# A change to a kernel

A Trainium2 kernel in raw Bass. Each change is traced through the code before it is run; then its result is given, and at the end why.

## The inputs

From the reference program:

~~~python
D_MODEL = 1024
BATCH = 1
SEQ = 256
DEPTH = 2
GRID_W = 64
CTX_LEN = 256
RET_HEADS = 4
RET_DK = 128
RET_DV = 256
RET_CHUNK = 128
RET_GAMMA_EXP0 = 5
NA_HEADS = 8
NA_DH = 64
NA_KH_MAX = 8
NA_KW = 16
FOU_GROUPS = 4
FOU_DG = 128
N_BRANCH = 3
D_FF = 2816
ROPE_BASE = 10000.0
LN_EPS = 1e-6
RET_QK_W = RET_HEADS * RET_DK
RET_V_W = RET_HEADS * RET_DV
NA_W = NA_HEADS * NA_DH
FOU_W = FOU_GROUPS * FOU_DG
SPLIT_SIZES = (RET_QK_W, RET_QK_W, RET_V_W, RET_V_W, NA_W, NA_W, NA_W, FOU_W, N_BRANCH * D_MODEL)
SPLIT_POINTS = tuple(sum(SPLIT_SIZES[:i + 1]) for i in range(len(SPLIT_SIZES) - 1))
D_IN = sum(SPLIT_SIZES)
DEEPNORM_ALPHA = (2 * DEPTH) ** 0.25
DEEPNORM_BETA = (8 * DEPTH) ** -0.25
kernel_name = 'hybrid_retention_natten_fnet_prefix_trunk'
~~~

The reference program's inputs, by name, type and shape:

~~~text
x: float32 [1, 256, 1024]
c: float32 [1, 1024]
ctx: float32 [1, 256, 1024]
c_ctx: float32 [1024]
ada_w: float32 [2, 1024, 9216]
ada_b: float32 [2, 9216]
ln_w: float32 [2, 3, 1024]
ln_b: float32 [2, 3, 1024]
ffa_w1: float32 [2, 1024, 2816]
ffa_w3: float32 [2, 1024, 2816]
ffa_w2: float32 [2, 2816, 1024]
mix_w_in: float32 [2, 1024, 8192]
ret_decay_logit: float32 [2, 2, 4]
ret_gn_w: float32 [2, 1024]
ret_gn_b: float32 [2, 1024]
ret_w_out: float32 [2, 1024, 1024]
na_rpb: float32 [2, 8, 15, 31]
na_w_out: float32 [2, 512, 1024]
fou_w_out: float32 [2, 512, 1024]
mix_w_o: float32 [2, 1024, 1024]
ffb_w1: float32 [2, 1024, 2816]
ffb_w3: float32 [2, 1024, 2816]
ffb_w2: float32 [2, 2816, 1024]
~~~

## The kernel

This version passes the check below. Parts that the changes do not touch are left out, as marked.

~~~python
import itertools
from contextlib import ExitStack
import concourse.bass as bass
from concourse import mybir
F32 = mybir.dt.float32
F32R = mybir.dt.float32r
ALU = mybir.AluOpType
ACT = mybir.ActivationFunctionType
AXX = mybir.AxisListType.X
P = 128
D = 1024
KD = D // P
SEQ = CTX = 256
TOK = SEQ + CTX
NT = TOK // P
LT = SEQ // P
DEPTH = 2
FF = 2816
# ... lines 19 to 24 stand in the diff
NH, DH = 8, 64
FG = 4
RPB_R, RPB_C = 15, 31
TAB = 128
QC, WC = 16, 32
NQ = GRID_W // QC
WIN = tuple(min(max(QC * j - 8, 0), GRID_W - WC) for j in range(NQ))
LOCAL = WC * ROWS
EPS = 1e-6
ALPHA = float((2 * DEPTH) ** 0.25)
C_RQ, C_RK, C_RV, C_RG = 0, 512, 1024, 2048
C_NQ, C_NK, C_NV, C_FU, C_GT = 3072, 3584, 4096, 4608, 5120
RING = 4
TAIL = RING
UN = 1024
SUBS = 3 * DEPTH
AR = 2
HEAD = 7
FFN_ADA = (0,) * HEAD + (2, 2, 2, 2, 0) * 3 + (0,) * HEAD
GATE_STEP = (12, 12)
LAST_ADA = (1,) * KD + (0,) * (KF - KD)
N_FIRST = KD
def ffn_steps(i):
    if i == SUBS - 1:
        return [(p, 0, SEQ) for p in range(KF)]
    return ([(p, 0, SEQ) for p in range(HEAD)] + [(p, 0, TOK) for p in range(HEAD, KF)] +
            [(p, SEQ, TOK) for p in range(HEAD)])
SWAP_AT = (9, 10, 14, 15, 16, 17, 18, 19)
ROPE_AT = (10, 11, 15, 16, 17, 18, 19, 19)
def ret_steps(l):
    first = [(r, 0, SEQ) for r in (*range(KD), *range(12, 16), *range(8, 12))]
    return first + [(r, SEQ, TOK) for r in ((*range(KD), *range(12, 16)) if l < DEPTH - 1 else ())] + [(r, SEQ, TOK) for r in range(8, 12)]
def ret_slots(l):
    out, j = [], 0
    for n, (r, lo, hi) in enumerate(ret_steps(l)):
        out.append(("unit", n, r, lo, hi))
        for _ in range(ROPE_AT.count(n)):
            out.append(("rope", j, ret_steps(l)[KD + j][0] - KD))
            j += 1
    return out
def plan():
# ... lines 66 to 71 left out
    for l in range(DEPTH):
# ... lines 73 to 77 left out
        put(("fu", l), 4)
# ... lines 79 to 86 left out
def trunk(nc, io, out):
# ... lines 88 to 90 left out
    with ctx:
        def sem(name):
            return ctx.enter_context(nc.semaphore(name))
        def sb(name, shape, dt=F32, scope=ctx):
            return scope.enter_context(nc.sbuf_tensor(name, shape, dt))
        ps = ctx.enter_context(nc.psum_tensor("ps", [P, 8, 512], F32))
# ... lines 97 to 124 left out
        acc = sb("acc", [P, 2, D])
        gateB = sb("gateB", [P, 2, D])
        gbias = sb("gbias", [P, D])
        crow = gbias[0:KD, 0:2 * P].rearrange("k (a p) -> k a p", a=2)
        class Scope(ExitStack):
            tag = ""
        with Scope() as s:
            lnw, lnb = sb("lnw", [P, D], scope=s), sb("lnb", [P, D], scope=s)
            tA, tB = sb("tA", [P, 2, D], scope=s), sb("tB", [P, 2, D], scope=s)
            adarow = tA[0:72, 1, 0:2 * P].rearrange("p (l c) -> p l c", l=DEPTH)
            pad = tA[0:NH * RPB_R, 0, 0:DEPTH * TAB].rearrange("p (l c) -> p l c", l=DEPTH)
        with Scope() as s:
            acch = sb("acch", [P, 2, D], F32R, scope=s)
            sb("before_accl", [P, 2, D], scope=s)
            accl = sb("accl", [P, 2, D], F32R, scope=s)
        with Scope() as s:
            rv = sb("rv", [P, NT, RH * DV], scope=s)
            dist = sb("dist", [P, 4, 2, SEQ], scope=s)
        with Scope() as s:
            fu = sb("fu", [P, FG, TOK], scope=s)
            fA = sb("fA", [P, 2, 2, 2 * P], scope=s)
            ft = sb("ft", [P, 2, SEQ], scope=s)
            fq = sb("fq", [P, 2, FN], scope=s)
        with Scope() as s:
            nk = sb("nk", [P, 4, TOK], scope=s)
            nv = sb("nv", [P, NQ + LT, 4 * P], scope=s)
        with Scope() as s:
            oh = sb("oh", [P, KD, TOK], F32R, scope=s)
            sg = sb("sg", [P, 3, TOK], scope=s)
        sb("low", [P, 6, D])
        with Scope() as ffn:
            g = sb("g", [P, KF, TOK], scope=ffn)
            sgf = sb("sgf", [P, 2, TOK], scope=ffn)
            stage_f = (sb("stage_h_f", [P, TAIL, SEQ], F32R, scope=ffn), sb("stage_l_f", [P, TAIL, SEQ], F32R, scope=ffn))
        with Scope() as mix:
            rgz = sb("rgz", [P, KD, TOK], scope=mix)
            with Scope() as s:
                kq = sb("kq", [P, 8, TOK], scope=s)
                dec = sb("dec", [P, 2, 4, SEQ], scope=s)
                dec2 = sb("dec2", [P, 2, SEQ], scope=s)
# ... lines 165 to 171 stand in the diff
                wo_x = sb("wo_x", [P, RING, 2, UN], F32R, scope=s)
            fh = sb("fh", [P, FG, TOK], F32R, scope=mix)
            fl = sb("fl", [P, FG, TOK], F32R, scope=mix)
            with Scope() as s:
                nq = sb("nq", [P, 2, NH // 2, NQ, P], scope=s)
            ah = sb("ah", [P, FG, TOK], F32R, scope=mix)
            al = sb("al", [P, FG, TOK], F32R, scope=mix)
            with Scope() as s:
                bias = sb("bias", [P, 4, ROWS, NQ * WC], scope=s)
                prob = sb("prob", [P, 4, TOK], scope=s)
                probT = sb("probT", [P, 2, TOK], scope=s)
            with Scope() as s:
                ol = sb("ol", [P, KD, TOK], F32R, scope=s)
        tab = nc.dram_tensor("rpb_table", [DEPTH, NH * RPB_R, QC, NQ * WC], F32).ap()
        loaded = [sem(f"loaded{i}") for i in range(RING)]
        w_rounded, w_split, unit_done = sem("w_rounded"), sem("w_split"), sem("unit_done")
        c_in, ident_in, const_in, pad_zero, pad_in, tab_in, dist_in, dft_in, adab_in = [
            sem(n) for n in ("c_in", "ident_in", "const_in", "pad_zero", "pad_in", "tab_in", "dist_in", "dft_in", "adab_in")]
        x_in, ctx_in, tables_set, c_turned, c_sig, c_silu = [sem(n) for n in ("x_in", "ctx_in", "tables_set", "c_turned", "c_sig", "c_silu")]
        scale_copied, shift_turned, shift_taken, shift_ctx = [sem(n) for n in ("scale_copied", "shift_turned", "shift_taken", "shift_ctx")]
        lg_abs, lg_exp, lg_ready = sem("lg_abs"), sem("lg_exp"), sem("lg_ready")
        ada_loaded = [sem(f"ada_loaded{i}") for i in range(AR)]
        ada_step, adab_turned, adab_copied, adab_ready = [sem(n) for n in ("ada_step", "adab_turned", "adab_copied", "adab_ready")]
        acc_hi, acc_lo, mean_ready = sem("acc_hi"), sem("acc_lo"), sem("mean_ready")
        gbias_in, first_mm, ada_mm, mod_taken, gate_ready, mods_ready = [sem(n) for n in ("gbias_in", "first_mm", "ada_mm", "mod_taken", "gate_ready", "mods_ready")]
        y_tile, ln_in, post_stat, post_rstd, x_ready = [sem(n) for n in ("y_tile", "ln_in", "post_stat", "post_rstd", "x_ready")]
        pre_stat, pre_rstd, pre_norm, h_turned, h_mod, h_hi, h_lo = [
            sem(n) for n in ("pre_stat", "pre_rstd", "pre_norm", "h_turned", "h_mod", "h_hi", "h_lo")]
        k_hi, k_lo, h_mod_act = sem("k_hi"), sem("k_lo"), sem("h_mod_act")
        y_half, h_mod_vec, slot_free = sem("y_half"), sem("h_mod_vec"), sem("slot_free")
        ff_sig, ff_gate, ff_mul = sem("ff_sig"), sem("ff_gate"), sem("ff_mul")
        stage_hi, stage_lo = sem("stage_hi"), sem("stage_lo")
        in_copied, rv_copied, nv_copied = sem("in_copied"), sem("rv_copied"), sem("nv_copied")
        rg_sig, rg_silu = sem("rg_sig"), sem("rg_silu")
        rope_swapped, rope_done = sem("rope_swapped"), sem("rope_done")
# ... lines 207 to 213 stand in the diff
            sem(n) for n in ("n_score", "n_max", "n_exp", "n_norm", "n_turn", "n_turnc", "n_out", "n_hi", "n_lo")]
        o_hi, o_lo = sem("o_hi"), sem("o_lo")
        g_sig, g_sum = sem("g_sig"), sem("g_sum")
        dve_step, pool_step = sem("dve_step"), sem("pool_step")
        stored = sem("stored")
        def tiles(i):
            return NT if i < SUBS - 2 else LT
        def htiles(i):
            return NT if i < SUBS - 1 else LT
        def post0(i):
            return sum(tiles(j) for j in range(i))
        def pre0(i):
            return sum(htiles(j) for j in range(i))
        def both(i):
            return tiles(i) == NT
        VEC_TILES = [(0, 1), (2, 1), (5, 1)]
        EDGE = (0, SUBS - 1)
        K_HALF = KD // 2
        def edge_halves(i, t):
            return LT * EDGE.index(i) + t + 1
        def act_modulated(i, t):
            return sum((j, k) not in VEC_TILES for j in range(i + 1) for k in range(htiles(j)) if (j, k) <= (i, t))
        def vec_modulated(i, t):
            return VEC_TILES.index((i, t)) + 1
        def eps_vec(which, i, t):
            return (i >= SUBS - 2 and t < LT) if which == 0 else (i, t) in VEC_TILES
        def y_tiles(i):
            return i + (1 if i > 1 else 0)
        def wo_late(u):
            for l in range(DEPTH):
                j = u - AT["wo", l] - RING
                if 0 <= j < RING:
                    return j
            return None
        def w_home(u):
            j = wo_late(u)
            if j is None:
                return wh[:, u % RING], wl[:, u % RING]
            j = (j + 2) % RING
# ... lines 253 to 287 left out
        f_items = [[(gr, s) for gr in range(FG) for s in range(2 if l < DEPTH - 1 else 1)] for l in range(DEPTH)]
# ... lines 289 to 292 left out
        f0 = [0, len(f_items[0])]
# ... lines 294 to 346 left out
        def _(sp):
# ... lines 348 to 407 left out
            def mixer(l):
# ... lines 409 to 416 left out
                for j in range(4):
                    unit(AT["fu", l] + j, rows(win, C_FU + j * P, P))
# ... lines 419 to 460 left out
        def _(act):
            A = nc.scalar
            def rounded(u):
# ... lines 464 to 468 left out
                A.activation(w_home(u)[0], raw[:, s, :], ACT.Copy).then_inc(w_rounded, 1)
            def normalise(i, t):
# ... lines 471 to 473 left out
                A.activation(tB[:, t % 2], x[:, t], ACT.Identity, scale=mv[:, 1, t, 2:3],
                             bias=mv[:, 1, t, 3:4]).then_inc(pre_norm, 1)
            def modulated(i, t, ks):
# ... lines 477 to 483 left out
                for k in ks:
                    ins = A.activation(tB[:, t % 2, k * P:(k + 1) * P], y[:, k], ACT.Identity, scale=modT[:, i % 2, 1, k, s:s + 1],
# ... lines 486 to 492 left out
            def high_half(i, t, half, done):
                ks = slice(half * K_HALF, (half + 1) * K_HALF)
                A.activation(hh[:, ks, t * P:(t + 1) * P], tB[:, t % 2].rearrange("p (k n) -> p k n", k=KD)[:, ks],
                             ACT.Copy).then_inc(done, 1)
            def high(i, t):
                if (i, t) in VEC_TILES:
                    act.wait_ge(h_mod_vec, vec_modulated(i, t))
                A.activation(hh[:, :, t * P:(t + 1) * P], tB[:, t % 2].rearrange("p (k n) -> p k n", k=KD),
                             ACT.Copy).then_inc(h_hi, 1)
            def stage(i, u, src, n, q):
# ... lines 503 to 512 left out
                A.activation(sh_[:, q % slots(i)], src[:, k0, half * SEQ:(half + 1) * SEQ], ACT.Copy).then_inc(stage_hi, 1)
# ... lines 514 to 527 left out
            def begin(i, u):
# ... lines 529 to 532 left out
                if i == 0:
                    normalise(i, 0)
                    act.wait_ge(unit_done, N_FIRST)
                    A.copy(gateB[0:2, 0], ps[0:2, 0:2].rearrange("p a n -> p (a n)")).then_inc(scale_copied, 1)
# ... lines 537 to 570 left out
            def ffn(i):
                u, m = AT["w13", i], ff0(i)
                B, steps = in_banks(i), ffn_steps(i)
                for q, (p, lo, hi) in enumerate(steps):
# ... lines 575 to 582 left out
                    A.activation(sgf[:, j, lo:hi], ps[:, B[2 * j], lo:hi], ACT.Sigmoid).then_inc(ff_sig, 1)
# ... lines 584 to 587 left out
                    if q == GATE_STEP[i + 1 < SUBS] - 1:
                        if i == 0:
                            A.activation(meanr[:], mean256[:], ACT.Copy).then_inc(mean_ready, 1)
                        for st in range(streams(i)):
                            act.wait_ge(ada_step, ada_ops[ada0(i) + KD] - streams(i) + st + 1)
                            A.activation(acch[:, st], acc[:, st], ACT.Copy).then_inc(acc_hi, 1)
                    rounded(v + 5)
                down(i, AT["w2", i], g, KF)
            def tables(q):
# ... lines 597 to 603 left out
                elif q == HEAD + 7 + DEPTH:
                    act.wait_ge(const_in, 16 * N_CONST)
                    A.activation(small[:, 0], lgt[:], ACT.Abs).then_inc(lg_abs, 1)
                    act.wait_ge(lg_abs, 1)
                    A.activation(small[:, 1], small[:, 0], ACT.Exp, scale=-1.0).then_inc(lg_exp, 1)
# ... lines 609 to 616 left out
            def decay(l, h):
# ... lines 618 to 621 left out
                A.activation(dec[:, h % 2, 0:2], dec[:, h % 2, 0:2], ACT.Exp)
                A.activation(dec2[:], dist[:, 2], ACT.Exp, scale=small[:, 5, f:f + 1])
                A.activation(dec[:, h % 2, 2:4], dist[:, 3], ACT.Exp, scale=small[:, 5, b:b + 1]).then_inc(dec_exp, 1)
            def retention(l):
# ... lines 626 to 629 left out
                for t, (h, s) in enumerate(items):
# ... lines 631 to 636 left out
                    A.activation(rq2[:, t % 2], y, ACT.Square).then_inc(r_sq, 1)
                    A.copy(kq[:, h::4, s * SEQ:(s + 1) * SEQ], y).then_inc(r_raw, 1)
            def exponent(l, t):
# ... lines 640 to 644 left out
                A.activation(prob[:, t % 4, 0:n], ps[:, SCORE_BANKS[t % 3], 0:n], ACT.Exp, bias=nmax[:, t % 3, 1:2],
                             accum_out=nmax[:, t % 3, 2:3]).then_inc(n_exp, 1)
            def attention(l, N):
                items, b = n_items[l], n0[l]
                def high(grp):
                    act.wait_ge(n_out, b + NQ * (grp + 1))
                    for a in range(2):
                        y, o = out_blocks(ps[:, 4 + grp % 2], (ah,), items[NQ * grp], a)
                        ins = A.copy(o[0], y)
                    ins.then_inc(n_hi, 1)
                for t in range(len(items) + 5):
                    if 3 <= t < len(items) + 3:
# ... lines 657 to 662 left out
                        A.copy(o[:, :, ::-1] if items[v][1] == 0 else o, y).then_inc(n_turnc, 1)
# ... lines 664 to 667 left out
                    if t == len(items):
                        act.wait_ge(n_score, b + len(items))
                        A.copy(oh[:, 0:4, 0:N], rgz[:, 0:4, 0:N]).then_inc(o_hi, 1)
                    if t == len(items) + 4:
                        act.wait_ge(n_out, b + len(items))
                        for p in (4, 6):
                            A.copy(oh[:, p:p + 2, 0:N], rgz[:, p:p + 2, 0:N]).then_inc(o_hi, 1)
# ... lines 675 to 677 left out
            def rope_swap(l, j):
                n, quarter = KD + j, DK // 4
                t, to = kq[:, ret_steps(l)[n][0] - KD, 0:SEQ], rp[:, j % 2, j // 2]
                act.wait_ge(in_copied, 4 + in0[l] + n + 1)
                for a in range(4):
                    b = a ^ 1
                    ins = A.copy(to[a * quarter:(a + 1) * quarter], t[b * quarter:(b + 1) * quarter])
                ins.then_inc(rope_swapped, 1)
            def mixer(l):
                i, N = 3 * l + 1, mid(l)
                u = AT["ret_in", l]
                for j in range(RET[l]):
                    rounded(u + 4 + j)
                    if j in SWAP_AT:
                        rope_swap(l, SWAP_AT.index(j))
                    if j == 6:
                        normalise(i, 2)
                    if j == 7:
                        modulate(i, 2)
                    if j == 8:
                        normalise(i, 3)
                    if j == 12:
                        modulate(i, 3)
                act.wait_ge(h_lo, pre0(i + 1))
                act.dma_start(dist[:], io["k_dist"]).then_inc(dist_in, 16)
                act.dma_start(dft_d[:], io["k_dft_d"]).then_inc(dft_in, 16)
                act.dma_start(dft_n[:], io["k_dft_n"]).then_inc(dft_in, 16)
                for p in range(4):
                    act.wait_ge(in_copied, 4 + in0[l] + max(n for n, (r, a, b) in enumerate(ret_steps(l)) if r // 2 == p) + 1)
                    if p == 0:
                        act.wait_ge(rope_done, 8 * (l + 1))
                    if p >= 2:
                        act.wait_ge(rg_silu, 4 * l + p - 1)
                    A.activation(rp[:, p % 2].rearrange("p a n -> p (a n)").rearrange("p (a n) -> p a n", a=2)[:, :, 0:N],
                                 rgz[:, 2 * p:2 * p + 2, 0:N], ACT.Sigmoid).then_inc(rg_sig, 1)
                act.wait_ge(lg_ready, 1)
                decay(l, 0)
                u = AT["rv", l]
                for k in range(KD):
                    rounded(u + 4 + k)
                retention(l)
# ... lines 719 to 734 stand in the diff
                    load_bias(act, l, h)
                for j in range(8):
                    rounded(u + 4 + j)
                    if j >= 4:
                        act.wait_ge(unit_done, u + j + 1)
                        for a in range(2):
                            p0 = DH * a
                            o, y = nq[p0:p0 + DH, :, j - 4, :, DH * a:DH * a + DH], ps[p0:p0 + DH, j - 4]
                            ins = A.activation(o[:, 0].rearrange("p j (r c) -> p j c r", r=ROWS)[:, :, ::-1, ::-1],
                                               y[:, 0:SEQ].rearrange("p (j c r) -> p j c r", c=QC, r=ROWS), ACT.Copy, scale=DH ** -0.5)
                            if N > SEQ:
                                ins = A.activation(o[:, 1].rearrange("p j (r c) -> p j c r", r=ROWS),
                                                   y[:, SEQ:N].rearrange("p (j c r) -> p j c r", c=QC, r=ROWS), ACT.Copy, scale=DH ** -0.5)
                        ins.then_inc(nq_copied, 1)
                u = AT["nv", l]
                for t in range(NT):
                    act.wait_ge(*((nv_tile, (NT - 1) * l + t + 1) if t < NT - 1 else (unit_done, u + 4)))
                    A.copy(nv[:, (0, NQ - 1, NQ, NQ + 1)[t]], ps[:, t]).then_inc(nv_copied, 1)
                    if t == 1:
                        act.wait_ge(nv_copied, NT * l + 2)
                        for j, src, p0, p1, q0 in NV_PARTS:
                            act.dma_start(nv[q0:q0 + p1 - p0, j], nv[p0:p1, src]).then_inc(nv_window, 16)
                    if t == LT:
                        for v in range(AHEAD):
                            exponent(l, v)
                attention(l, N)
                u = AT["merge", l]
                def gate(v, mm, w):
                    act.wait_ge(unit_done, v + 2 * w + 1)
                    act.wait_ge(g_sum, 40 * l + 5 * mm + 2 * w + 1)
                    A.activation(sg[:, w, 0:N], ps[:, (0 if mm else 7, 2, 5)[w], 0:N], ACT.Sigmoid).then_inc(g_sig, 1)
                for mm in range(KD):
                    v = u + 5 * mm
                    rounded(v + 4)
                    gate(v, mm, 0)
                    rounded(v + 5)
                    rounded(v + 6)
                    gate(v, mm, 1)
                    if mm == KD - 1:
# ... lines 774 to 786 left out
            A.activation(c2s, ps[:, 5, 0:2 * KD].rearrange("p (a k) -> p a k", a=2), ACT.Sigmoid).then_inc(c_sig, 1)
# ... lines 788 to 860 left out
        def _(dve):
# ... lines 862 to 897 left out
            def take_mods(s, w, bank, scale):
# ... lines 899 to 902 left out
                V.scalar_tensor_tensor(out=modT[:, s % 2, w, :, 0:ns], in0=y[:, :, 0:ns], scalar=scale, in1=b, op0=ALU.mult,
# ... lines 904 to 1297 left out
            def mixer(l):
# ... lines 1299 to 1306 left out
                    bank = B[n % 4]
                    if n == 0:
                        residual(i, 3)
                    if n == 2:
                        front(i, 2)
                    if n == 5:
                        front(i, 3)
                    if n == 10:
                        rest(i, 2)
                    if n == 14:
                        rest(i, 3)
                    split(u + n + 4)
                    dst = rgz[:, r, lo:hi] if r < KD else kq[:, r - KD, lo:hi]
                    dve.wait_ge(unit_done, u + n + 1)
                    V.tensor_copy(dst, ps[:, bank, lo:hi]).then_inc(in_copied, 1)
                for p in range(4):
                    dve.wait_ge(rg_sig, 4 * l + p + 1)
                    w = rgz[:, 2 * p:2 * p + 2, 0:N]
                    V.tensor_tensor(w, w, rp[:, p % 2].rearrange("p a n -> p (a n)").rearrange("p (a n) -> p a n", a=2)[:, :, 0:N],
                                    ALU.mult).then_inc(rg_silu, 1)
                decays(l)
                u = AT["rv", l]
                for k in range(KD - TAIL):
                    split(u + 4 + k)
                for t in range(NT):
                    if t == NT - 1:
                        probs(l, 0)
                    if t < NT - 1:
                        dve.wait_ge(rv_tile, (NT - 1) * l + t + 1)
                    else:
                        dve.wait_ge(unit_done, u + KD)
                    y = ps[:, 2 * t:2 * t + 2].rearrange("p a n -> p (a n)").rearrange("p (h n) -> p h n", h=RH)
                    m = vmean[:, t % 2]
                    link(V.tensor_reduce(m, y, AXX, ALU.add))
                    link(V.tensor_scalar(m, m, 1.0 / DV, None, ALU.mult))
                    V.tensor_tensor(rv[:, t].rearrange("p (h n) -> p h n", h=RH), y,
                                    m.unsqueeze(2).broadcast_to([P, RH, DV]), ALU.subtract).then_inc(rv_copied, 1)
                retention(l)
                for j in range(4):
                    split(AT["fu", l] + 4 + j)
                    copy_in(fu[:, j, 0:N], AT["fu", l] + j, j)
                for t in range(len(f_items[l]) + 2):
                    if t < len(f_items[l]):
# ... lines 1350 to 1356 stand in the diff
                        if v >= 2:
                            dve.wait_ge(f_lo, f0[l] + v - 1)
                        even, odd = ps[:, 6 + v % 2, 0:FN], fq[:, v % 2]
                        V.tensor_tensor(ft[:, v % 2, 0:FN], even, odd, ALU.add)
                        V.tensor_tensor(ft[:, v % 2, FN:SEQ], even[:, MIRROR], odd[:, MIRROR], ALU.subtract).then_inc(f_sum, 1)
                    if t >= 2:
                        gr, s = f_items[l][t - 2]
                        dve.wait_ge(f_hi, f0[l] + t - 1)
                        V.tensor_tensor(fl[:, gr, s * SEQ:(s + 1) * SEQ], ft[:, t % 2],
                                        f(fh[:, gr, s * SEQ:(s + 1) * SEQ]), ALU.subtract).then_inc(f_lo, 1)
                u = AT["na_in", l]
                for j in range(4):
                    split(u + j + 4)
                    copy_in(nk[:, j], u + j, j)
                    ada(i, j)
                if both(i):
                    for j in range(4):
                        split(u + 4 + j + 4)
                        ada(i, 4 + j)
                else:
                    for j in range(4):
                        split(u + 4 + j + 4)
                    for j in range(4):
                        ada(i, 4 + j)
                for st in range(streams(i)):
                    take_gates(i, st, (6 - 2 * st, 7 - 2 * st))
                for t in range(AHEAD):
                    maximum(l, t)
                for n in range(KD, MERGE_ADA):
                    ada(i, n)
                attention(l, N)
                u = AT["merge", l]
                for mm in range(KD):
                    v, q = u + 5 * mm, 5 + 40 * l + 5 * mm
                    z = rgz[:, mm, 0:N]
                    def gated(w, out, bank, uu):
                        dve.wait_ge(g_sig, 3 + 24 * l + 3 * mm + w + 1)
                        dve.wait_ge(unit_done, v + uu)
                        V.tensor_tensor(out, sg[:, w, 0:N], ps[:, bank, 0:N], ALU.mult).then_inc(g_sum, 1)
                    split(v + 4)
# ... lines 1397 to 1433 left out
        def _(pe):
            T = nc.tensor
            def three(out, a, b, start, stop):
                T.matmul(out, a[0], b[0], start=start, stop=False)
                T.matmul(out, a[0], b[1], start=False, stop=False)
                return T.matmul(out, a[1], b[0], start=False, stop=stop)
            def ready(u):
                pe.wait_ge(w_split, u + 1)
            def keep_busy(bank, wide, narrow=0):
                for n in (512,) * wide + (256,) * narrow:
                    T.matmul(ps[:, bank, 0:n], ident[:], ident[:].unsqueeze(1).broadcast_to([P, n // P, P]), start=True, stop=True)
# ... lines 1445 to 1458 left out
            def edge_unit(i, u, bank, n):
# ... lines 1460 to 1462 left out
                for kt in range(KD):
# ... lines 1464 to 1466 left out
                    T.matmul(ps[:, bank, 0:n], w, hh[:, kt, 0:n], start=kt == 0, stop=False)
                    T.matmul(ps[:, bank, 0:n], w, hl[:, kt, 0:n], start=False, stop=False)
                ready(u)
                for kt in range(KD):
                    ins = T.matmul(ps[:, bank, 0:n], wl[:, s, kt * P:(kt + 1) * P], hh[:, kt, 0:n], start=False, stop=kt == KD - 1)
                ins.then_inc(unit_done, 1)
            def first(u):
                s = u % RING
                pe.wait_ge(loaded[s], 16 * (u // RING + 1))
                for h in range(2):
                    ins = T.matmul(ps[0:2, h, :], c2[:, :, u], raw[:, s, h * 512:(h + 1) * 512], start=u == 0, stop=u == KD - 1)
                ins.then_inc(unit_done, 1)
            def shift_turn(st):
# ... lines 1480 to 1482 left out
                for k in range(KD):
                    ins = T.transpose(ps[:, 6 + k // 4, (k % 4) * P:(k % 4 + 1) * P], acc[:, st, k * P:(k + 1) * P], ident[:])
                ins.then_inc(shift_turned, 1)
            def ada_gates(i, st, banks):
                pe.wait_ge(ada_step, ada_ops[ada0(i) + KD])
                for h in range(2):
                    T.matmul(ps[:, banks[h], :], mean256[:], acc[:, st, h * 512:(h + 1) * 512], start=True, stop=True).then_inc(ada_mm, 1)
            def split_gates(i, st, banks):
                pe.wait_ge(mean_ready, 1)
                pe.wait_ge(acc_lo, acc_splits(i) + st + 1)
                for h in range(2):
                    w = slice(h * 512, (h + 1) * 512)
                    T.matmul(ps[:, banks[h], :], meanr[:], acch[:, st, w], start=True, stop=False)
                    T.matmul(ps[:, banks[h], :], meanr[:], accl[:, st, w], start=False, stop=True).then_inc(ada_mm, 1)
            def ada_mods(i, w, bank):
                pe.wait_ge(ada_step, ada_ops[ada0(i) + (w + (2 if i >= 0 else 1)) * KD])
                for k in range(KD):
                    for st in range(htiles(i + 1) // LT):
                        c = 2 * (w * KD + k) + st
                        ins = T.matmul(ps[:, bank, c:c + 1], acc[:, st, k * P:(k + 1) * P], mean256[:, 0:1], start=True, stop=True)
                ins.then_inc(ada_mm, 1)
            def ada_turns(i, w):
                pe.wait_ge(ada_step, ada_ops[ada0(i) + (w + 2) * KD])
                for st in range(htiles(i + 1) // LT):
                    for k in range(KD):
                        ins = T.transpose(ps[:, free_bank(i, st) + k // 4, (k % 4) * P:(k % 4 + 1) * P], acc[:, st, k * P:(k + 1) * P], ident[:])
                ins.then_inc(ada_mm, 1)
            def mixer_turn(i, w, st):
# ... lines 1511 to 1515 left out
                for k in range(KD):
                    ins = T.transpose(ps[:, b0 + k // 4, (k % 4) * P:(k % 4 + 1) * P], acc[:, st, k * P:(k + 1) * P], ident[:])
                ins.then_inc(ada_mm, 1)
            def turn(i, t):
                b = h_bank(i, t)
                pe.wait_ge(pre_norm, pre0(i) + t + 1)
                for k in range(KD):
                    ins = T.transpose(ps[:, b + k // 4, (k % 4) * P:(k % 4 + 1) * P], tB[:, t % 2, k * P:(k + 1) * P], ident[:])
# ... lines 1524 to 1674 left out
            def ret_scores(l, t):
# ... lines 1676 to 1679 left out
                for j, kt in enumerate(range(NT) if s == 0 else range(LT, NT)):
                    ins = T.matmul(ps[:, 2 * (t % 2) + j // 2, (j % 2) * SEQ:(j % 2 + 1) * SEQ],
# ... lines 1682 to 1684 left out
            def retention(l):
                items, b = r_items[l], r0[l]
                def values(t):
# ... lines 1688 to 1692 left out
                    for a in range(2):
                        for j, kt in enumerate(kts):
# ... lines 1695 to 1697 left out
                            ins = T.matmul(ps[:, 4 + t % 2, a * SEQ:(a + 1) * SEQ], rv[:, kt, c:c + P], rp[:, t % 2, j],
                                           start=j == 0, stop=j == len(kts) - 1)
                    ins.then_inc(r_out, 1)
                def variance(t):
# ... lines 1702 to 1704 left out
                    for q in range(LT):
                        for a in range(2):
                            ins = T.matmul(ps[:, 6, q:q + 1], rq2[:, t % 2, a, q * P:(q + 1) * P], mean256[:, 0:1],
                                           start=a == 0, stop=a == 1)
                    ins.then_inc(r_var, 1)
                def spread(t):
# ... lines 1711 to 1713 left out
                    for q in range(LT):
                        ins = T.matmul(ps[:, 7, q * P:(q + 1) * P], rve[:, t % 4, q:q + 1].broadcast_to([P, P]), ident[:],
# ... lines 1716 to 1731 left out
                form_a(AT["fu", l], 0, (hh, hl), mid(l))
# ... lines 1733 to 1735 left out
                form_a(AT["fu", l] + 1, 1, (hh, hl), mid(l))
                spread(last)
            def scores(l, t):
# ... lines 1739 to 1743 left out
                if s == 0:
                    q = nq[:, 0, pr, j]
                    T.matmul(bank[:, 0:LOCAL], q, nk[:, pr, ROWS * WIN[j]:ROWS * WIN[j] + LOCAL], start=True, stop=True)
                    T.matmul(bank[:, LOCAL:LOCAL + CTX], q, nk[:, pr, SEQ:TOK], start=True, stop=True).then_inc(n_score, 1)
                else:
                    T.matmul(bank[:, 0:CTX], nq[:, 1, pr, j], nk[:, pr, SEQ:TOK], start=True, stop=True).then_inc(n_score, 1)
            def attention(l):
                items, b = n_items[l], n0[l]
                def turned(t):
# ... lines 1753 to 1755 left out
                    for j in range(key_n(items[t]) // P):
                        w = slice(j * P, (j + 1) * P)
                        ins = T.transpose(ps[:, 2 + t % 2, w], prob[:, t % 4, w], ident[:])
                    ins.then_inc(n_turn, 1)
                def values(t):
# ... lines 1761 to 1768 left out
                    for m, kt in enumerate(kts):
                        ins = T.matmul(ps[:, 4 + grp % 2, j * P:(j + 1) * P], nv[:, kt, pr * P:(pr + 1) * P], probT[:, t % 2, m * P:(m + 1) * P],
# ... lines 1771 to 1781 left out
                    if t >= 4:
                        values(t - 4)
            def mixer(l):
                i, N, src = 3 * l + 1, mid(l), (hh, hl)
                c0 = in0[l] + 1
                def inputs(u, idx, n, j0=0):
                    for j in range(j0, 4):
                        pe.wait_ge(in_copied, c0 + idx + j)
                        form_a(u + j, j, src, n)
                u = AT["ret_in", l]
                B = in_banks(i)
                pe.wait_ge(h_lo, pre0(i) + LT)
                for n, (r, lo, hi) in enumerate(ret_steps(l)):
                    if n >= 4:
                        pe.wait_ge(in_copied, c0 + 3 + n - 3)
                    if n == X_UNITS:
                        pe.wait_ge(h_lo, pre0(i + 1))
                    form_a(u + n, B[n % 4], src, hi, n0=lo)
                    if n == 7:
                        turn(i, 2)
                    if n == 11:
                        turn(i, 3)
                def rv_banks(t):
                    if t in (0, 3):
                        pe.wait_ge(in_copied, c0 + 3 + RET[l])
                def nv_banks(t):
                    pe.wait_ge(nq_copied, 4 * l + t + 1)
                def first_scores():
                    pe.wait_ge(rv_copied, NT * l + 1)
                    pe.wait_ge(rope_done, 8 * (l + 1))
                    ret_scores(l, 0)
                token_form(AT["rv", l], KD, D, rv_tile, (1, 2, 0, 3), rv_banks, {NT - 2: first_scores})
                retention(l)
                for j in range(2, 4):
                    pe.wait_ge(in_copied, c0 + RET[l] + j)
                    form_a(AT["fu", l] + j, j, src, N)
                pe.wait_ge(r_fin, r0[l] + len(r_items[l]))
                for t in range(len(f_items[l]) + 1):
                    if t < len(f_items[l]):
                        gr, s = f_items[l][t]
# ... lines 1822 to 1832 stand in the diff
                        form_a(AT["na_in", l], 0, src, TOK)
# ... lines 1834 to 1839 stand in the diff
                            for a in range(2):
                                ins = T.matmul(ps[:, 6 + v % 2, part * FN:(part + 1) * FN], fA[:, v % 2, a, part * P:(part + 1) * P],
                                               dft_n[:, a, part, :], start=a == 0, stop=a == 1)
                        ins.then_inc(f_two, 1)
                u = AT["na_in", l]
                pe.wait_ge(in_copied, c0 + 3 + RET[l] + 4)
                inputs(u, RET[l] + 4, TOK, 1)
                inputs(u + 4, RET[l] + 8, N)
                pe.wait_ge(f_lo, f0[l] + len(f_items[l]))
                def attention_ahead():
                    if both(i):
                        ada_gates(i, 1, (4, 5))
                    pe.wait_ge(nq_zero, 2 * l + 2)
                    pe.wait_ge(nv_copied, NT * l + 2)
                    for t in range(AHEAD):
                        scores(l, t)
                token_form(AT["nv", l], 4, 512, nv_tile, range(NT), nv_banks, {1: lambda: ada_gates(i, 0, (6, 7)), LT: attention_ahead})
                pe.wait_ge(gate_ready, gate_halves(i + 1))
                attention(l)
                u = AT["merge", l]
                for mm in range(KD):
                    v, sgn, smn = u + 5 * mm, 24 * l + 3 * mm, 40 * l + 5 * mm
                    pe.wait_ge(g_sig, sgn + 1)
                    if mm:
                        form_a(v, 0, src, N)
                    pe.wait_ge(g_sum, smn + 1)
                    form_a(v + 1, 1, (oh, ol), N, src_at={0: (o_lo, 3 * l + 1), 4: (o_lo, 3 * l + 2), 6: (o_lo, 3 * l + 3)} if mm == 0 else {})
                    pe.wait_ge(g_sig, sgn + 2)
                    form_a(v + 2, 2, src, N)
                    if mm == 3:
                        mixer_turn(i, 0, 0)
                    pe.wait_ge(g_sum, smn + 4)
                    if mm == 0:
                        pe.wait_ge(n_lo, g0[l] + groups[l])
                    form_a(v + 3, 3, (ah, al), N, kts=4, last=False, view=by_token)
                    form_a(v + 3, 4, (fh, fl), N, kts=4, row=4)
                    pe.wait_ge(g_sig, sgn + 3)
                    form_a(v + 4, 5, src, N)
                    if mm == 3 and htiles(i + 1) == NT:
                        mixer_turn(i, 0, 1)
# ... lines 1880 to 1882 left out
            for a in range(2):
                T.transpose(ps[:, 5, a * KD:(a + 1) * KD], crow[:, a], ident[0:KD, 0:KD]).then_inc(c_turned, 1)
            pe.wait_ge(c_silu, 1)
            for u in range(N_FIRST):
                first(u)
                if u == RING - 1:
                    pe.wait_ge(adab_in, 16 * DEPTH)
                    for l in range(DEPTH):
                        T.transpose(ps[:, 6, l * 72:(l + 1) * 72], adarow[:, l, :], ident[0:72, 0:72]).then_inc(adab_turned, 1)
                if u in (5, 6):
                    turn(0, u - 5)
            pe.wait_ge(adab_copied, 1)
            shift_turn(0)
            pe.wait_ge(scale_copied, 1)
            for k in range(KD):
                c = 2 * (KD + k)
                ins = T.transpose(ps[:, 0, c:c + 2], gateB[0:2, 0, k * P:(k + 1) * P], ident[0:2, 0:2])
            ins.then_inc(first_mm, 1)
            shift_turn(1)
            keep_busy(1, 5)
            pe.sem_inc(ada_mm, 1)
            pe.wait_ge(mods_ready, 2)
            for l in range(DEPTH):
                ffn(3 * l)
                mixer(l)
                ffn(3 * l + 2)
def constants():
    import numpy as np
    f32 = np.float32
    k = {"k_ident": np.eye(P, dtype=f32)}
    C, S = np.zeros((P, SEQ), f32), np.zeros((P, SEQ), f32)
    pos = np.arange(SEQ) % ROWS * GRID_W + np.arange(SEQ) // ROWS
    q = DK // 4
    freq = (f32(10000.0) ** (-np.arange(q, dtype=f32) / f32(q))).astype(f32)
    for half, p in enumerate((pos // GRID_W, pos % GRID_W)):
        ang = p.astype(f32)[None, :] * freq[:, None]
        for a in range(2):
            rows = slice(half * 2 * q + a * q, half * 2 * q + (a + 1) * q)
            C[rows], S[rows] = np.cos(ang), np.sin(ang)
        S[half * 2 * q:half * 2 * q + q] *= -1
# ... lines 1923 to 1929 stand in the diff
    both = np.stack([np.cos(ang) * s, -np.sin(ang) * s], 1).astype(f32)
    k["k_dft_n"] = np.ascontiguousarray(both[:, :, 0:FN].reshape(2, P, 2, FN).transpose(1, 0, 2, 3))
    tile = np.arange(NQ)
    cq = QC * tile[None] + QC - 1 - (np.arange(P) % QC)[:, None]
    first = np.clip(cq - 8, 0, GRID_W - 16)[:, :, None]
    ck = (np.array(WIN)[:, None] + np.arange(WC)[None])[None]
    inside = (ck >= first) & (ck < first + 16)
    k["k_wmask"] = np.where(inside, 0, -1e30).astype(f32).reshape(P, NQ * WC)
    key = pos.reshape(2, P).T[:, :, None].astype(f32)
    qry = pos.astype(f32)[None, None, :]
    k["k_dist"] = np.ascontiguousarray(np.stack([np.maximum(qry - key, 0), np.maximum(key - qry, 0),
                                                 qry + CTX - key, SEQ - qry + key], 1).astype(f32))
    return k
_INS = ['x', 'c', 'ctx', 'c_ctx', 'ada_w', 'ada_b', 'ln_w', 'ln_b', 'ffa_w1', 'ffa_w3', 'ffa_w2', 'mix_w_in',
        'ret_decay_logit', 'ret_gn_w', 'ret_gn_b', 'ret_w_out', 'na_rpb', 'mix_w_o',
        'ffb_w1', 'ffb_w3', 'ffb_w2']
def kernel(**inputs):
    import numpy as np
    import concourse.bacc as bacc
    from concourse.bass_utils import run_bass_kernel_spmd
    nc = bacc.Bacc("TRN2", target_bir_lowering=False, num_devices=1, dynamic_dma_scratch_size=512)
    arrays, io = {}, {}
    both = [("na_fou_w_out", np.concatenate([inputs["na_w_out"], inputs["fou_w_out"]], axis=1))]
    for name, a in [(n, inputs[n]) for n in _INS] + both + list(constants().items()):
        a = np.ascontiguousarray(a)
        arrays[f"in_{name}"] = a
        io[name] = nc.dram_tensor(f"in_{name}", a.shape, mybir.dt.from_np(a.dtype), kind="ExternalInput").ap()
    out = nc.dram_tensor("out_0", (1, SEQ, D), F32, kind="ExternalOutput").ap()
    trunk(nc, io, out)
    r = run_bass_kernel_spmd(nc, [arrays], core_ids=[0])
    return r.results[0]["out_0"]
~~~

## The check

Each version is built for the chip and then run in the instruction-level simulator with its race detector on. The run must end, and the outputs must be finite and agree with the reference within bounds. A version can fail by a data race, a semaphore race, a deadlock, NaN or inf, wrong values, a read of memory that it has not written, or a refusal by the build. The simulator fills memory that was never written with NaN and refuses most reads of bytes that still belong to an earlier tile. The race detector takes semaphore waits and drains, with what follows from them, as order. Queue order serves between TensorE's matmuls and transposes, except in the row-tile case below; on another engine it does not order a compute instruction's write after an earlier compute instruction's read, whatever the distance. It also counts as data races, when nothing orders them, two engines on one PSUM bank and 32-partition quadrant, reads included; two matmuls from different row tiles of one tiling mode into one bank and quadrant; and two Pool instructions in which different Q7 cores both read or both write the same 16 partitions, the cores being counted from each operand's start partition. A wait on an engine's compute instruction covers its earlier compute instructions. Most reads of SBUF or PSUM bytes last written under another tensor's name are refused, padding included.

## Change 1, to the kernel above

~~~diff
--- before.py
+++ after.py
@@ -19,6 +19,7 @@
 KF = FF // P
 GRID_W = 64
 ROWS = SEQ // GRID_W
+FH = P // 2
 FN = SEQ // 2 + 2
 MIRROR = slice(FN - 1, 3, -1)
 RH, DK, DV = 4, 128, 256
@@ -165,7 +166,7 @@
                 rp = sb("rp", [P, 2, 4, SEQ], scope=s)
                 rq2 = sb("rq2", [P, 2, 2, SEQ], scope=s)
                 sb("before_dft", [P, 768], scope=s)
-                dft_d = sb("dft_d", [P, 2 * P], scope=s)
+                dft_d = sb("dft_d", [P, P], scope=s)
                 dft_n = sb("dft_n", [P, 2, 2, FN], scope=s)
             with Scope() as s:
                 stage_m = (sb("stage_h_m", [P, KD, SEQ], F32R, scope=s), sb("stage_l_m", [P, KD, SEQ], F32R, scope=s))
@@ -207,7 +208,7 @@
         dec_arg, dec_exp, dec_ready = sem("dec_arg"), sem("dec_exp"), sem("dec_ready")
         rv_tile, nv_tile, r_score, r_prob, r_out, r_sq, r_raw, r_var, r_vare, r_rstd, r_spread, r_taken, r_fin = [
             sem(n) for n in ("rv_tile", "nv_tile", "r_score", "r_prob", "r_out", "r_sq", "r_raw", "r_var", "r_vare", "r_rstd", "r_spread", "r_taken", "r_fin")]
-        f_one, f_onec, f_two, f_odd, f_sum, f_hi, f_lo = [sem(n) for n in ("f_one", "f_onec", "f_two", "f_odd", "f_sum", "f_hi", "f_lo")]
+        f_one, f_zero, f_onec, f_ones, f_two, f_odd, f_sum, f_hi, f_lo = [sem(n) for n in ("f_one", "f_zero", "f_onec", "f_ones", "f_two", "f_odd", "f_sum", "f_hi", "f_lo")]
         bias_in = [sem(f"bias_in{i}") for i in range(4)]
         bias_masked, nq_zero, nv_window, nq_copied = [sem(n) for n in ("bias_masked", "nq_zero", "nv_window", "nq_copied")]
         n_score, n_max, n_exp, n_norm, n_turn, n_turnc, n_out, n_hi, n_lo = [
@@ -719,16 +720,24 @@
                 u = AT["fu", l]
                 for j in range(4):
                     rounded(u + 4 + j)
-                for t in range(len(f_items[l]) + 1):
+                for t in range(len(f_items[l]) + 2):
                     if t < len(f_items[l]):
-                        act.wait_ge(f_two, f0[l] + t + 1)
+                        act.wait_ge(f_one, f0[l] + t + 1)
                         if t >= 2:
-                            act.wait_ge(f_sum, f0[l] + t - 1)
-                        A.copy(fq[:, t % 2], ps[:, 6 + t % 2, FN:2 * FN]).then_inc(f_odd, 1)
-                    if t >= 1:
-                        gr, s = f_items[l][t - 1]
-                        act.wait_ge(f_sum, f0[l] + t)
-                        A.copy(fh[:, gr, s * SEQ:(s + 1) * SEQ], ft[:, (t - 1) % 2]).then_inc(f_hi, 1)
+                            act.wait_ge(f_two, f0[l] + t - 1)
+                        y = ps[:, 4 + t % 2, 0:2 * P].rearrange("p (a n) -> p a n", a=2)
+                        A.copy(fA[:, t % 2, :, P + 1:P + FH], y[:, :, FH + 1:P])
+                        A.activation(fA[:, t % 2, :, P + FH + 1:2 * P], y[:, :, P - 1:FH:-1], ACT.Copy, scale=-1.0).then_inc(f_ones, 1)
+                    if 1 <= t < len(f_items[l]) + 1:
+                        v = t - 1
+                        act.wait_ge(f_two, f0[l] + v + 1)
+                        if v >= 2:
+                            act.wait_ge(f_sum, f0[l] + v - 1)
+                        A.copy(fq[:, v % 2], ps[:, 6 + v % 2, FN:2 * FN]).then_inc(f_odd, 1)
+                    if t >= 2:
+                        gr, s = f_items[l][t - 2]
+                        act.wait_ge(f_sum, f0[l] + t - 1)
+                        A.copy(fh[:, gr, s * SEQ:(s + 1) * SEQ], ft[:, t % 2]).then_inc(f_hi, 1)
                 u = AT["na_in", l]
                 act.wait_ge(r_fin, r0[l] + len(r_items[l]))
                 for h in range(4):
@@ -1350,7 +1359,11 @@
                         dve.wait_ge(f_one, f0[l] + t + 1)
                         if t >= 2:
                             dve.wait_ge(f_two, f0[l] + t - 1)
-                        V.tensor_copy(fA[:, t % 2], ps[:, 4 + t % 2].rearrange("p (a n) -> p a n", a=2)).then_inc(f_onec, 1)
+                        if t == 0:
+                            V.memset(fA[:, :, :, P:2 * P:FH], 0.0).then_inc(f_zero, 1)
+                        y = ps[:, 4 + t % 2, 0:2 * P].rearrange("p (a n) -> p a n", a=2)
+                        V.tensor_copy(fA[:, t % 2, :, 0:FH + 1], y[:, :, 0:FH + 1])
+                        V.tensor_copy(fA[:, t % 2, :, FH + 1:P], y[:, :, FH - 1:0:-1]).then_inc(f_onec, 1)
                     if 1 <= t < len(f_items[l]) + 1:
                         v = t - 1
                         dve.wait_ge(f_odd, f0[l] + v + 1)
@@ -1822,11 +1835,12 @@
                         pe.wait_ge(in_copied, c0 + 3 + RET[l] + gr + 1)
                         if t >= 2:
                             pe.wait_ge(f_onec, f0[l] + t - 1)
+                            pe.wait_ge(f_ones, f0[l] + t - 1)
                         else:
                             pe.wait_ge(dft_in, 32 * (l + 1))
                         for a in range(2):
                             c = s * SEQ + a * P
-                            ins = T.matmul(ps[:, 4 + t % 2, a * SEQ:(a + 1) * SEQ], fu[:, gr, c:c + P], dft_d[:], start=True, stop=True)
+                            ins = T.matmul(ps[:, 4 + t % 2, a * P:(a + 1) * P], fu[:, gr, c:c + P], dft_d[:], start=True, stop=True)
                         ins.then_inc(f_one, 1)
                     if t == 1:
                         pe.wait_ge(in_copied, c0 + 3 + RET[l] + 1)
@@ -1834,6 +1848,9 @@
                     if t >= 1:
                         v = t - 1
                         pe.wait_ge(f_onec, f0[l] + v + 1)
+                        pe.wait_ge(f_ones, f0[l] + v + 1)
+                        if v == 0:
+                            pe.wait_ge(f_zero, l + 1)
                         if v >= 2:
                             pe.wait_ge(f_sum, f0[l] + v - 1)
                         for part in range(2):
@@ -1923,7 +1940,7 @@
     k["k_rope_c"], k["k_rope_s"] = C, S
     d = np.arange(P)
     ang = 2 * np.pi * (np.outer(d, d) % P) / P
-    k["k_dft_d"] = np.concatenate([np.cos(ang), np.sin(ang)], 1).astype(f32)
+    k["k_dft_d"] = np.concatenate([np.cos(ang)[:, 0:FH + 1], np.sin(ang)[:, 1:FH]], 1).astype(f32)
     n = pos
     ang = 2 * np.pi * (np.outer(n, n) % SEQ) / SEQ
     s = 1 / np.sqrt(SEQ * P)
~~~

### Trace

1. Hunks in diff order.
   - `FH = P // 2` adds the constant 64.
   - `dft_d` shrinks from [P, 256] to [P, 128], so `dft_n` starts 512 bytes lower.
   - Semaphores `f_zero` and `f_ones` are added.
   - The ScalarE Fourier loop grows to `len + 2` trips. It gains two reads of bank `4 + t % 2` into `fA` and moves the `fh` copy to item t-2.
   - VectorE replaces one full `fA` copy by a memset and two copies of the cosine half.
   - TensorE stage one writes 128 columns per `a`, 256 in all, into bank `4 + t % 2`, and waits on `f_ones`.
   - TensorE stage two waits on `f_ones` and `f_zero`.
   - `k_dft_d` holds 65 cosine columns and 63 sine columns.

2. Does the packing agree with the unpacking? `np.cos(ang)[:, 0:FH + 1]` gives columns 0..64, and `np.sin(ang)[:, 1:FH]` gives columns 65..127 for k = 1..63. The total is 128, which matches `dft_d`.
   - Cosine: `fA[..., 0:65]` takes y[0..64]. `fA[..., 65:128]` takes `y[:, :, FH - 1:0:-1]`, which is 63..1. Element k gets y[128-k], as cos(128-k) = cos(k) requires.
   - Sine: `fA[..., 129:192]` takes y[65..127]. `fA[..., 193:256]` takes y[127..65] times -1. For k = 65 that is -y[127], which is -sin(63), as required.
   - Zeros: `P:2*P:FH` is 128 and 192, which are sin(0) and sin(64).

   Each source and destination run has 65 or 63 elements on both sides. All 256 columns of both slots are written, so neither stale bytes nor wrong values follow from the packing.

3. Are the operands legal? ScalarE and VectorE read fp32 PSUM and write fp32 SBUF, which the Trainium skill's PSUM page allows. The negative step is in a free dimension. The memset is [P, 2, 2, 2] in SBUF. The matmul output of 128 fp32 columns at 0 or 128 fits one 2 KiB bank. Nothing here calls for a refusal.

4. Does the moved `dft_n` meet new bytes? From the start of its scope, `kq` 16384, `dec` 8192, `dec2` 2048, `rp` 8192, `rq2` 4096 and the pad 3072 sum to 41984. `dft_d` is now 41984..42496 and `dft_n` 42496..44576. Formerly the pair ended at 45088, so the new range lies inside the old one. Both loads are issued together in `mixer`. Of the later occupants, `prob` lies over these bytes, and its scores come after TensorE's `pe.wait_ge(f_lo, f0[l] + len(f_items[l]))`. That closes it.

5. Can ScalarE's first `fA` write meet an older occupant? `fA` shares low bytes with `rv`, which TensorE reads in retention. Before the Fourier loop TensorE executes `pe.wait_ge(r_fin, ...)`, and ScalarE now waits on `f_one`, posted by a later matmul. TensorE completes matmuls in order, so those reads precede the write. VectorE's memset also follows its `f_one` wait. The two engines write disjoint columns.

6. Do the counts run? Layer 0 has 8 items and layer 1 has 4 (f0 = 0, 8).
   - Trip 0: TensorE posts `f_one` = 1. ScalarE posts `f_ones` = 1; VectorE posts `f_zero` = 1 and `f_onec` = 1.
   - Trip 1: TensorE posts `f_one` = 2, then stage two of item 0 waits for `f_onec`, `f_ones` and `f_zero` at 1 and posts `f_two` = 1. ScalarE posts `f_ones` = 2, waits for `f_two` >= 1 and posts `f_odd` = 1. VectorE then posts `f_sum` = 1.
   - Trip 3: TensorE's stage one waits for `f_onec` and `f_ones` >= 2. ScalarE waits for `f_one` >= 4 and `f_two` >= 2, so `fA[:, 1]` is free of item 1. It later waits for `f_sum` >= 2 before copying item 1 to `fh`; VectorE posted that in trip 2.
   - Trip 9: ScalarE waits for `f_sum` >= 8 and posts `f_hi` = 8. VectorE takes it for item 7.

   In layer 1, `f_zero` reaches 2 and `pe.wait_ge(f_zero, l + 1)` asks for 2. There is no cycle, and each new semaphore has one posting engine.

7. Are the two `fA` halves complete before stage two? `f_ones` sits on ScalarE's second instruction and `f_onec` on VectorE's second copy. A wait on either covers the earlier one on that engine. Reuse of the PSUM bank by TensorE at trip t waits for both at t-1, so TensorE is apart from both readers.

8. Are the two readers apart from each other? In trip 0 ScalarE does `act.wait_ge(f_one, f0[l] + t + 1)` with value 1, then reads `y = ps[:, 4 + t % 2, 0:2 * P]...` in bank 4, all 128 partitions. VectorE does `dve.wait_ge(f_one, f0[l] + t + 1)` with value 1, a memset into SBUF, then two reads of the same bank 4. Neither waits on `f_ones`, `f_onec` or `f_zero` of the other. Those three are awaited only by TensorE in the printed hunks.

   Does some other wait order them? In trip 0 the next cross-wait is `dve.wait_ge(f_odd, ...)` in trip 1, after VectorE's bank 4 reads of trip 0. It therefore cannot place them after ScalarE's. ScalarE's `f_sum` wait comes later still. In trip 3, bank 5, both wait for `f_one` >= 4 and `f_two` >= 2, which again release both together. VectorE's latest ScalarE values there, `f_odd` and `f_hi` at 2, belong to trips up to 2 and precede ScalarE's bank 5 reads of trip 3.

   Different columns do not help. The Trainium skill's PSUM page says any two engines on one bank and quadrant collide, read against read included, even at disjoint columns. The check counts this as a data race.

9. Bank 6 + v % 2 was also read by both engines, but there VectorE waits on `f_odd`, posted by ScalarE's copy. The pair on bank 4 + t % 2 has no such link.

10. Weighing: algebra, space, counts and buffer reuse close. One fault remains: unordered ScalarE and VectorE reads of banks 4 and 5, present in every trip and first met in trip 0 of layer 0. It depends on the absence of an ordering edge rather than on timing, so the race detector should report it. The forecast is a PSUM bank conflict between these reads.

Verdict before the run: it fails with a data race (chance of passing: 4 in 100).

### Result

The version failed with a data race.

~~~text
PsumBankConflict: PSUM bank conflict (core 0): DVE READ(ps) and the earlier Activation READ(ps) both use PSUM bank 4, partitions 0-31, and nothing orders them: the earlier instruction is Activation instruction #395 and engine DVE is only synchronized with Activation instructions through #393.
Prior Instruction I-2445 : ACT Activation out=[dt.float32@fA_set+193:[[1024, 128], [256, 2], [1, 63]]] in=[dt.float32@ps_set+2175:[[4096, 128], [128, 2], [-1, 63]], 0, -1, 0] func=ActivationFunctionType.Copy  update:S[f_ones]++1
Current Instruction I-6690 : DVE TensorCopy out=[dt.float32@fA_set:[[1024, 128], [256, 2], [1, 65]]] in=[dt.float32@ps_set+2048:[[4096, 128], [128, 2], [1, 65]]] 
~~~

## Trying a fix

Step 8 found this. I-2445, Activation #395, is the negated copy reading bank 4 from `ps_set+2175`; I-6690 is VectorE's 65-column read from `ps_set+2048`. DVE's knowledge stops at #393. A VectorE wait on `f_ones` supplies the missing edge in both banks, every trip.

~~~diff
--- before.py
+++ after.py
@@ -1363,4 +1363,5 @@
                             V.memset(fA[:, :, :, P:2 * P:FH], 0.0).then_inc(f_zero, 1)
                         y = ps[:, 4 + t % 2, 0:2 * P].rearrange("p (a n) -> p a n", a=2)
+                        dve.wait_ge(f_ones, f0[l] + t + 1)
                         V.tensor_copy(fA[:, t % 2, :, 0:FH + 1], y[:, :, 0:FH + 1])
                         V.tensor_copy(fA[:, t % 2, :, FH + 1:P], y[:, :, FH - 1:0:-1]).then_inc(f_onec, 1)
~~~

`f_ones` at `f0[l] + t + 1` covers both ScalarE reads of item t, so VectorE's two reads follow them. The new risk is a cycle, but ScalarE reaches that post needing `f_sum` only through item t-3, which VectorE posted in trip t-2, and `f_two` through item t-2. TensorE already awaits both readers before reusing the bank. No space changes. A second fault hidden behind the first remains possible, but the traced counts and layouts close. Chance of passing: 88 in 100.

The patched version passed the check.

The pass confirms that the `f_ones` wait cures the race while keeping the whole change; the patched version was not run on a chip. The cause's "every trip" is false: only trips with `t < len(f_items[l])` read these banks, 8 of 10 in layer 0 and 4 of 6 in layer 1. The overlap of the two engines' reads of one item's bank is given up. TensorE's two `f_ones` waits become redundant, since `f_onec` now follows `f_ones`.

## Why change 1 failed

The check counts as a data race two engines on one PSUM bank and 32-partition quadrant that nothing orders, reads included, and the Trainium skill's PSUM page states the same rule. Before the change VectorE alone read bank `4 + t % 2` in the Fourier loop, in one full copy, so no second reader existed.

A chip would be harmed where the reads overlap: that page measures ScalarE-read against VectorE-read raising `PSUM_COLLISION`, with readers mostly getting wrong data.

The trace in hindsight. Step 8 decided it: after the shared `f_one` wait, VectorE's next ScalarE wait, on `f_odd`, comes too late. The run named exactly such a pair.

Step 8 is false in one number: "`f_odd` and `f_hi` at 2". Before trip 3 VectorE has waited for `f_odd` at 2, but `dve.wait_ge(f_hi, f0[l] + t - 1)` at t = 2 asks for 1. The conclusion stands.

Step 10 is false in "present in every trip": layer 0 has ten trips and only the eight with `t < len(f_items[l])` read these banks.

The patched version's pass supports the packing, the smaller `dft_d` and the counts, all of which it keeps; it only adds one wait. The trace named no second fault, and none showed.

To carry over. When a change lets two engines access one PSUM bank and 32-partition quadrant, reads included, check that a wait or a chain of waits orders the two, since a shared wait on the matmul does not order its two readers and disjoint columns of one bank and quadrant still collide.
